# Two-layer latent/context network with hyena convolution, differential attention and FFN

A Trainium2 kernel in Tile, and a series of changes to it. Each change is traced through the code, then its result is given.

The kernel runs two layers over 512 latent and 256 context tokens; each layer joins a hyena convolution branch, a two-map attention branch and a pooling branch through sigmoid gates, and then applies a gated FFN. Most matrix products run on the tensor engine in three passes over hi/lo float32r splits, with weights streamed through the rotating `wr`, `wh` and `wl` buffers and sums held in the PSUM tags `x` and `d`. The scalar engine does copies, squares and table functions, the vector engine does the elementwise work, and the sync queue issues the loads and stores. Each phase opens a pool whose tags have fixed slot counts. Dependencies between traced instructions, the order in which the code first writes the tiles of one tag, and the return of a slot after its last read or write all order the work.

## The kernel

This version passes the check below. Parts that the changes do not touch are left out, as marked.

~~~python
import math
from contextlib import ExitStack
import numpy as np
import concourse.bass as bass
import concourse.tile as tile
from concourse import mybir
from concourse._compat import with_exitstack
F32 = mybir.dt.float32
F32R = mybir.dt.float32r
AF = mybir.ActivationFunctionType
ALU = mybir.AluOpType
AX = mybir.AxisListType
P = 128
D = 1024
L = 512
C = 256
T = L + C
KD = 8
FH = 22
HEADS = 4
EPS = 1e-6
WIN = (2, 4, 8, 16)
PADC = 8
MAGIC = 12582912.0
INV2PI = 0.15915494309189535
PI_LO = 3.1415925
# ... lines 27 to 30 left out
NCOL = 121
FFN_PARTS = ((6, 6, 5, 5), (8, 7, 7))
GF = (((1, 1, 0), (0, 1, 1)) * 3 + ((1, 1, 1), (1, 2, 2)), ((2, 1, 2), (2, 1, 2), (2, 1, 2), (2, 2, 2)))
# ... lines 34 to 93 left out
def layouts(inp):
# ... lines 95 to 108 left out
    def tiles(w, n):
        k, m = w.shape[1] // P, w.shape[2] // n
        return np.ascontiguousarray(w.reshape(-1, k, P, m, n).transpose(0, 3, 2, 1, 4)).reshape(-1, m, P, k * n)
    d["w_mod_first"] = tiles(inp["w_mod"][0:1, :, 0:2 * D], P)
    d["w_in"] = tiles(inp["w_in"], P)
    d["w_out"] = tiles(inp["w_out"], P)
    d["w_ffn_in"] = tiles(inp["w_ffn_in"], P)
    d["w_ffn_out"] = tiles(inp["w_ffn_out"], P)
    for n in ("w_attn_o", "w_pool_o", "w_hy_o"):
        d[n] = tiles(inp[n], 2 * P)
    for n in ("x", "ctx", "w_mod", "lam_qk", "w_pool", "hf_w1", "hf_w2", "hf_w3", "hy_bias", "final_g"):
        d[n] = np.ascontiguousarray(inp[n])
    return d
@with_exitstack
def build(ctx: ExitStack, tc: tile.TileContext, io: dict, out: bass.AP, dbg=None):
    nc = tc.nc
    V, A, PE, SP, G = nc.vector, nc.scalar, nc.tensor, nc.sync, nc.gpsimd
    cst = ctx.enter_context(tc.tile_pool(name="cst", bufs=1))
    sm = ctx.enter_context(tc.tile_pool(name="sm", bufs=4))
    wp = ctx.enter_context(tc.tile_pool(name="wp", bufs=2))
    keep = ctx.enter_context(tc.tile_pool(name="keep", bufs=1))
    dr = ctx.enter_context(tc.tile_pool(name="dr", bufs=1, space=bass.MemoryType.DRAM))
    uid = [0]
    def nm(s):
        uid[0] += 1
        return f"{s}{uid[0]}"
    ph = {}
    def phase(name, **tags):
        st = ExitStack()
        ph["pool"] = st.enter_context(tc.tile_pool(name=name, bufs=1, reuse_waits="tile"))
        ph["tags"] = tags
        return st
    def PT(tag, n, shape, dt=F32):
        size, cnt = ph["tags"][tag]
        assert int(np.prod(shape[1:])) * 4 <= size, (tag, n, shape)
        return ph["pool"].tile(shape, dt, tag=tag, name=nm(n), bufs=cnt)
    def TA(n, dt=F32R, shape=None):
        return keep.tile(shape or [P, T], dt, tag="a", name=nm(n), bufs=16)
    def TH(n, dt=F32):
        return keep.tile([P, T], dt, tag="h", name=nm(n), bufs=8)
    def TP(n, dt=F32, shape=None):
        return PT("p", n, shape or [P, min(ph["tags"]["p"][0] // 4, T)], dt)
    def TB(n, dt=F32, shape=None):
        return PT("b", n, shape or [P, 512], dt)
    def FB(tag, n, dt=F32, shape=None):
        return PT(tag if tag in ph["tags"] else "b", n, shape or [P, 512], dt)
    def SM(n, w, bufs=4):
        return sm.tile([P, w], F32, tag=f"sm{w}x{bufs}", name=nm(n), bufs=bufs)
    def CT(n, shape, dt=F32):
        return cst.tile(shape, dt, tag=n, name=n)
    ps = {}
    def open_psum(layer):
        st = ExitStack()
        ps["pool"] = st.enter_context(tc.tile_pool(name=f"ps{layer}", bufs=4, space=bass.MemoryType.PSUM))
        ps["layer"] = layer
        return st
    def PX(n="x"):
        return ps["pool"].tile([P, 512], F32, tag="x", name=nm(n), bufs=4)
    LAT, CTX = (0, L), (L, C)
    HALF = ((0, 256), (256, 256))
    class Acc:
        def __init__(self, rng):
            self.rng = rng
            if ps["layer"] == 0:
                t = ps["pool"].tile([P, 1024], F32, tag="d", name=nm("d"), bufs=2)
                self.aps = [t[:, c:c + n] for c, n in rng]
                end = rng[-1][0] + rng[-1][1]
                self.whole = [(t[:, rng[0][0]:end], rng[0][0], end - rng[0][0])]
            else:
                t = ps["pool"].tile([P, 512], F32, tag="d", name=nm("d"), bufs=4)
                self.aps = [t[:, c:c + n] if c < L else PX("dx")[:, 0:n] for c, n in rng]
                self.whole = [(a, c, n) for a, (c, n) in zip(self.aps, rng)]
        def segs(self):
            return [(a, c, n) for a, (c, n) in zip(self.aps, self.rng)]
        def pieces(self):
            return self.whole
    def split_to(hi, lo, src):
        A.copy(hi, src)
        V.tensor_tensor(out=lo, in0=src, in1=hi.bitcast(F32), op=ALU.subtract)
    ahead = [0]
    def units(src, K, mts, xs, rng, evict):
        per = 2 if K <= 4 else 1
        def step(m):
            n = K * per * P
            raw = wp.tile([P, 1024], F32, tag="wr", name=nm("wr"), bufs=3)
            SP.dma_start(out=raw[:, 0:n], in_=src(m))
            wh = wp.tile([P, 1024], F32R, tag="wh", name=nm("wh"), bufs=2)
            wl = wp.tile([P, 1024], F32R, tag="wl", name=nm("wl"), bufs=2)
            with tc.high_priority(offset=ahead[0]):
                split_to(wh[:, 0:n], wl[:, 0:n], raw[:, 0:n])
            x = xs() if callable(xs) else xs
            for j in range(per):
                acc = Acc(rng)
                for k in range(K):
                    for pi, (w, xi) in enumerate(((wh, 0), (wh, 1), (wl, 0))):
                        c0 = (k * per + j) * P
                        for o, c, nn in acc.segs():
                            PE.matmul(o, w[:, c0:c0 + P], x[k][xi][:, c:c + nn],
                                      start=(k == 0 and pi == 0), stop=(k == K - 1 and pi == 2))
                evict(m + j, acc)
        return [lambda m=m: step(m) for m in mts]
    def rstd(src, n, inv_n, name):
        t = SM(name + "t", n)
        V.tensor_scalar(out=t[:], in0=src, scalar1=inv_n, scalar2=EPS, op0=ALU.mult, op1=ALU.add)
        s = SM(name + "s", n)
        A.activation(s[:], t[:], AF.Sqrt)
        r = SM(name + "r", n)
        V.reciprocal(r[:], s[:])
        q = SM(name + "q", n)
        V.tensor_tensor(out=q[:], in0=r[:], in1=r[:], op=ALU.mult)
        V.tensor_tensor(out=q[:], in0=q[:], in1=t[:], op=ALU.mult)
        V.tensor_scalar(out=q[:], in0=q[:], scalar1=-0.5, scalar2=1.5, op0=ALU.mult, op1=ALU.add)
        r2 = SM(name + "z", n)
        V.tensor_tensor(out=r2[:], in0=r[:], in1=q[:], op=ALU.mult)
        return r2
    def spread(r, j0, n):
        dg = TB("dg")
        for j in range(n):
            V.tensor_scalar(out=dg[:, j * P:(j + 1) * P], in0=ident[:], scalar1=r[:, j0 + j:j0 + j + 1],
                            scalar2=None, op0=ALU.mult)
        o = PX("sp")
        PE.matmul(o[:, 0:n * P], ones[:], dg[:, 0:n * P], start=True, stop=True)
        return o[:, 0:n * P]
    def sumsq_add(st, hk, c0, n):
        cs = slice(c0, c0 + n)
        if c0 not in st:
            st[c0] = keep.tile([P, L], F32, tag="ssq", name=nm("ssq"), bufs=2)
            A.activation(st[c0][:, 0:n], hk[:, cs], AF.Square)
        else:
            sq = TB("sq")
            A.activation(sq[:, 0:n], hk[:, cs], AF.Square)
            V.tensor_tensor(out=st[c0][:, 0:n], in0=st[c0][:, 0:n], in1=sq[:, 0:n], op=ALU.add)
    def stats(src, n):
        o = PX("st")
        for j in range(n):
            PE.matmul(o[:, j:j + 1], src[:, j * P:(j + 1) * P], ones[:, 0:1], start=True, stop=True)
        return o[:, 0:n]
    def norm_range(hs, st, rng, g, sh, a):
        c0, n = rng
        s = 0 if c0 < L else 1
# ... lines 249 to 251 left out
        for k in range(KD):
            if len(a) <= k:
                a.append((TA("ah"), TA("al")))
            hi, lo = a[k]
            t = TB("nt")
            V.scalar_tensor_tensor(out=t[:, 0:n], in0=hs[k][:, cs], scalar=g[s][:, k:k + 1], in1=b,
                                   op0=ALU.mult, op1=ALU.mult)
            A.activation(hi[:, cs], t[:, 0:n], AF.Identity, bias=sh[s][:, k:k + 1])
            V.scalar_tensor_tensor(out=lo[:, cs], in0=t[:, 0:n], scalar=sh[s][:, k:k + 1],
                                   in1=hi[:, cs].bitcast(F32), op0=ALU.add, op1=ALU.subtract)
    cols = [CT(f"cols{l}", [P, NCOL]) for l in range(2)]
    mods = [CT(f"mod{l}", [P, 48, 2]) for l in range(2)]
    cact = CT("cact", [P, 8, 2])
    def first_norm(hs, more):
        o = PX("mo")
        ov = o[:, 0:16].rearrange("p (m v) -> p m v", v=2)
        acc = [[TB("ma") for _ in range(2)] for _ in range(2)]
        big = PT("kl", "xt", [P, 3, 1024])
        xt = [big[:, i] for i in range(3)] + [PT("u", "xt", [P, 1024])[:] for _ in range(2)]
        xt.append(PT("kc", "xt", [P, 1024])[:])
        ss = SM("ss", 24)
        sr = SM("sr", 6)
        for i in range(8):
            if i == 2:
                for j in range(6):
                    src = io["x"][0, j * P:(j + 1) * P] if j < 4 else io["ctx"][0, (j - 4) * P:(j - 3) * P]
                    SP.dma_start(out=xt[j], in_=src)
            hv = [TA("wm", F32, [P, 512]) for _ in range(2)]
            for h in range(2):
                SP.dma_start(out=hv[h][:], in_=io["w_mod_first"][0, 8 + i, :, h * 512:(h + 1) * 512])
            src = io["w_mod"][0][i * P:(i + 1) * P, 0:1024]
            if i < 7:
                t = PT("y", "wm", [P, 1024]) if i < 4 else wp.tile([P, 1024], F32, tag="wr", name=nm("wr"), bufs=3)
                SP.dma_start(out=t[:], in_=src)
                rows = [t[:, 0:512], t[:, 512:1024]]
            else:
                rows = [PT("mh", "wm", [P, 512])[:] for _ in range(2)]
                for h in range(2):
                    SP.dma_start(out=rows[h], in_=src[:, h * 512:(h + 1) * 512])
            for k in range(8):
                PE.matmul(ov[:, i, :], hv[k // 4][:, (k % 4) * P:(k % 4 + 1) * P], cact[:, k, :],
                          start=(k == 0), stop=(k == 7))
            for v in range(2):
                for h in range(2):
                    if i == 0:
                        V.tensor_scalar(out=acc[v][h][:], in0=rows[h], scalar1=cact[:, i, v:v + 1], scalar2=None,
                                        op0=ALU.mult)
                    else:
                        V.scalar_tensor_tensor(out=acc[v][h][:], in0=rows[h], scalar=cact[:, i, v:v + 1],
                                               in1=acc[v][h][:], op0=ALU.mult, op1=ALU.add)
            if i == 2:
                for j in range(6):
                    sq = ps["pool"].tile([P, 1024], F32, tag="d", name=nm("d"), bufs=2)
                    for q in range(4):
                        qs = slice(q * 256, q * 256 + 256)
                        A.activation(sq[:, qs], xt[j][:, qs], AF.Square, accum_out=ss[:, j * 4 + q:j * 4 + q + 1])
            if i == 2:
                V.tensor_reduce(out=sr[:], in_=ss[:].rearrange("p (j q) -> p j q", q=4), axis=AX.X, op=ALU.add)
                r = rstd(sr[:], 6, 1.0 / D, "n")
                for j in range(6):
                    V.tensor_scalar(out=xt[j], in0=xt[j], scalar1=r[:, j:j + 1], scalar2=None, op0=ALU.mult)
                for k in range(8):
                    tp = Acc([LAT, CTX])
                    for j in range(6):
                        ap, c0, _ = tp.segs()[j // 4]
                        PE.transpose(ap[:, j * P - c0:(j + 1) * P - c0], xt[j][:, k * P:(k + 1) * P], ident[:])
                    for ap, c0, n in tp.pieces():
                        A.copy(hs[k][:, c0:c0 + n], ap)
        for v in range(2):
            for m in range(8):
                PE.matmul(o[:, 16 + v * 8 + m:17 + v * 8 + m], acc[v][m // 4][:, (m % 4) * P:(m % 4 + 1) * P],
                          ones[:, 0:1], start=True, stop=True)
        for v in range(2):
            V.tensor_tensor(out=mods[0][:, 8:16, v], in0=ov[:, :, v], in1=cols[0][:, R_BM + 8:R_BM + 16],
                            op=ALU.add)
            V.tensor_tensor(out=mods[0][:, 0:8, v], in0=o[:, 16 + v * 8:24 + v * 8],
                            in1=cols[0][:, R_BM:R_BM + 8], op=ALU.add)
        g, sh = norm_cols(0, 0, 2)
        a = []
        for k in range(8):
            hi, lo = TA("ah"), TA("al")
            for s, (c0, n) in enumerate((LAT, CTX)):
                cs = slice(c0, c0 + n)
                A.activation(hi[:, cs], hs[k][:, cs], AF.Identity, scale=g[s][:, k:k + 1], bias=sh[s][:, k:k + 1])
# ... lines 336 to 368 left out
    def step():
        while background:
            try:
                whole[0], cost = next(background[0])
                return cost
            except StopIteration:
                background.pop(0)
        return None
    def pump(n=1):
        while n > 0:
            c = step()
            if c is None:
                return
            n -= c
    def settle():
        while not whole[0]:
            step()
    def finish(n=0):
        while len(background) > n and step() is not None:
            pass
    def norm_cols(l, which, nv):
# ... lines 390 to 392 left out
        for v in range(nv):
            t = CT(nm(f"g{l}{which}{v}"), [P, 8])
            V.scalar_tensor_tensor(out=t[:], in0=mods[l][:, sc * 8:sc * 8 + 8, v], scalar=1.0,
                                   in1=cols[l][:, r:r + 8], op0=ALU.add, op1=ALU.mult)
            s = CT(nm(f"s{l}{which}{v}"), [P, 8])
            V.tensor_copy(s[:], mods[l][:, (sc - 1) * 8:sc * 8, v])
            g.append(t)
            sh.append(s)
        return g, sh
    HY0 = dict(fm=(3072, 4), mh=(3072, 2), b=(2048, 10), y=(4096, 4), w=(4096, 1), u=(6144, 2),
               kl=(14336, 1), kc=(6144, 1))
    HY1 = dict(fm=(2048, 4), b=(2048, 13), y=(4096, 4), u=(6144, 2), kl=(14336, 2))
    psum = open_psum(0)
    pst = phase("hyena0", **HY0)
    SP.dma_start(out=cact[:], in_=io["cc"])
    SP.dma_start(out=cols[0][:], in_=io["cols"][0])
    ident = CT("ident", [P, P])
    SP.dma_start(out=ident[:], in_=io["ident"])
    ones = CT("ones", [P, P])
    V.memset(ones[:], 1.0)
    A.activation(cact[:], cact[:], AF.Silu)
    dfth, dftl, idfth, idftl = (CT(n, [P, 2, P], F32R) for n in ("dfth", "dftl", "idfth", "idftl"))
    idft = CT("idft", [P, 2, P])
    sgn = CT("sgn", [P, 2])
    def transforms():
        dft = TB("dftraw")
        SP.dma_start(out=dft[:, 0:256], in_=io["dft"].rearrange("p r f -> p (r f)"))
        SP.dma_start(out=idft[:], in_=io["idft"])
        SP.dma_start(out=sgn[:], in_=io["sgn"])
        split_to(dfth[:].rearrange("p r f -> p (r f)"), dftl[:].rearrange("p r f -> p (r f)"), dft[:, 0:256])
        split_to(idfth[:], idftl[:], idft[:])
    def sin_of(dst, src, b, f):
        w = src.shape[1]
        x, t = FB("fx", "sx")[:, 0:w], FB("fx", "sn")[:, 0:w]
        V.tensor_scalar(out=x, in0=src, scalar1=b, scalar2=f, op0=ALU.add, op1=ALU.mult)
        V.tensor_scalar(out=t, in0=x, scalar1=INV2PI, scalar2=MAGIC, op0=ALU.mult, op1=ALU.add)
        V.tensor_scalar(out=t, in0=t, scalar1=-MAGIC, scalar2=None, op0=ALU.add)
        for cc in (C1, C2, C3):
            V.scalar_tensor_tensor(out=x, in0=t, scalar=-cc, in1=x, op0=ALU.mult, op1=ALU.add)
        V.tensor_scalar(out=x, in0=x, scalar1=PI_LO, scalar2=-PI_LO, op0=ALU.min, op1=ALU.max)
        A.activation(dst, x, AF.Sin)
    def mlp_steps(l, res):
        W = T if l == 0 else L
        rng = [LAT, CTX] if l == 0 else [LAT]
        z = [FB("fx", "z", F32, [P, W]) if l else PT("fm", "z", [P, W]) for _ in range(2)]
        for d in range(2):
            SP.dma_start(out=z[d][0:33, 0:W], in_=io["zt"][:, d, 0:W])
        w12 = FB("fx", "w12", shape=[P, 2, 64])
        SP.dma_start(out=w12[0:33, 0, :], in_=io["hf_w1"][l])
        SP.dma_start(out=w12[0:64, 1, :], in_=io["hf_w2"][l])
        SP.dma_start(out=w12[64:128, 1, :], in_=io["hf_w2"][l])
        w3 = PT("w", "w3", [P, 2, 512])
        cl = cols[l]
        yield False, 0
        h = z
        for i in range(2):
            acc = [(PX("ml")[:, 0:n], c0, n) for c0, n in rng]
            for d in range(2):
                rs = slice(64 * d, 64 * d + 64)
                ks = rs if i else slice(0, 33)
                for o, c0, nn in acc:
                    PE.matmul(o[rs, :], w12[ks, i, :], h[d][ks, c0:c0 + nn], start=True, stop=True)
            hn = FB("fx", "fh", F32, [P, W]) if l else PT("fm", "fh", [P, W])
            for o, c0, nn in acc:
                sin_of(hn[:, c0:c0 + nn], o, cl[:, R_HF + 2 * i:R_HF + 1 + 2 * i],
                       cl[:, R_HF + 1 + 2 * i:R_HF + 2 + 2 * i])
            h = [hn, hn]
            if i == 0:
                for d in range(2):
                    SP.dma_start(out=w3[64 * d:64 * d + 64].rearrange("p o c -> p (o c)"),
                                 in_=io["hf_w3"][l][:, d * 1024:(d + 1) * 1024])
            yield False, 5
        hh, hl = PT("mh", "fhh", [P, W], F32R), PT("mh", "fhl", [P, W], F32R)
        res.append((hh, hl, w3))
        split_to(hh[:, 0:W], hl[:, 0:W], h[0][:, 0:W])
        yield False, 1
    def w3_cols(mlp, cg):
        w = FB("fl", "w3s", F32R, [P, 2, 2, P])
        src = mlp[2][:, :, cg * P:(cg + 1) * P]
        A.copy(w[:, 0], src)
        V.tensor_tensor(out=w[:, 1], in0=src, in1=w[:, 0].bitcast(F32), op=ALU.subtract)
        return w
    def filter_steps(l, mlp, cg, lat, rinv, seg_out):
        hh, hl, _ = mlp
        w3 = w3_cols(mlp, cg)
        nb = 4 if lat else 2
        base = 0 if lat else L
        q0 = 0 if lat else 4
        cc = slice(cg * P, cg * P + P)
# ... lines 482 to 484 left out
        G = {}
        def seg(dl, cur, cb, pr, pb):
            K, done = seg_out(dl + nb - 1)
            for r in range(2):
                V.scalar_tensor_tensor(
                    out=K[:, :, r, :],
                    in0=cur[1 - r][:, cb * 256:cb * 256 + 256].rearrange("p (o c) -> p o c", o=2),
                    scalar=sgn[:, r:r + 1],
                    in1=pr[r][:, pb * 256:pb * 256 + 256].rearrange("p (o c) -> p o c", o=2),
                    op0=ALU.mult, op1=ALU.add)
            done()
# ... lines 496 to 553 left out
    def spectra(l, mlp, cg, lat):
        rinv = SM("rinv", 2, bufs=8)
        K = PT("kl" if lat else "kc", "K", [P, 7 if lat else 3, 2, 2, P])
        for _ in filter_steps(l, mlp, cg, lat, rinv[:], lambda i: (K[:, i], lambda: None)):
            pass
        return K, rinv
    rinv1 = CT("rinv1", [P, 4, 2])
    ksp = dr.tile([4, P, 7, 512], F32, name="ksp")
    def spectra_steps():
        res = []
        yield from mlp_steps(1, res)
        def place(cg, i):
            t = FB("fx", "K", F32, [P, 2, 2, P])
            return t, lambda: SP.dma_start(out=ksp[cg, :, i, :], in_=t[:].rearrange("p o r c -> p (o r c)"))
        for cg in range(4):
            yield from filter_steps(1, res[0], cg, True, rinv1[:, cg, :], lambda i, cg=cg: place(cg, i))
        yield True, 0
    def forward(vh, vl, nb):
        u = PT("u", "U", [P, 3, nb, P])
        w = nb * P
# ... lines 574 to 597 left out
    class Conv:
        def __init__(self, l, mlp, cg, lat):
            self.l, self.mlp, self.cg, self.lat = l, mlp, cg, lat
            self.nb = 4 if lat else 2
            self.w = self.nb * P
            self.base = 0 if lat else L
            self.ready = False
        def filt(self):
            if not self.ready:
                if self.l:
                    self.K, self.rinv = PT("kl", "K", [P, 7, 2, 2, P]), rinv1[:, self.cg, :]
                    SP.dma_start(out=self.K[:].rearrange("p i o r c -> p (i o r c)"),
                                 in_=ksp[self.cg].rearrange("p i f -> p (i f)"))
                else:
                    self.K, self.rinv = spectra(self.l, self.mlp[0], self.cg, self.lat)
                self.ready = True
        def start(self, v, x1, x2):
# ... lines 615 to 627 left out
            self.U = forward(vh, vl, nb)
        def first(self):
            self.y = spectral(self.K, 0, self.U, self.nb)
        def middle(self):
# ... lines 632 to 645 left out
        def second(self):
            nb, w = self.nb, self.w
            ds = slice(self.base, self.base + w)
            y = spectral(self.K, 1, self.U, nb)
            o = PX("yo")
            for i in range(nb):
                for r in range(2):
                    PE.matmul(o[:, i * P:(i + 1) * P], y[:, i, r, :], idft[:, r, :], start=(r == 0), stop=(r == 1))
            V.scalar_tensor_tensor(out=self.x2[:, ds], in0=o[:, 0:w], scalar=self.rinv[:, 1:2],
                                   in1=self.x2[:, ds], op0=ALU.mult, op1=ALU.mult)
    swap = list(range(16, 32)) + list(range(0, 16))
    def layer(l, a, hs, pst, prepare):
        last = l == 1
        cx = not last
        W = T if cx else L
# ... lines 661 to 667 left out
        if l:
            hsp = dr.tile([KD, P, T], F32, name=f"hsp{l}")
# ... lines 670 to 673 left out
        ysp = dr.tile([4, P, T], F32, name=f"ysp{l}")
        gsp = dr.tile([24, P, T], F32, name=f"gsp{l}")
        def gate(mt, acc):
            g = TP("gt") if "p" in ph["tags"] else TH("gt")
            for o, c0, nn in acc.pieces():
                A.activation(g[:, c0:c0 + nn], o, AF.Sigmoid)
            SP.dma_start(out=gsp[mt - 28, :, 0:W], in_=g[:, 0:W])
        gates = units(win, 8, range(28, 52), a, rng, gate)
        def fill(n):
            for _ in range(n):
                if gates:
                    gates.pop(0)()
        fm = {}
        def short(mt, acc):
            j = mt - 16
            y = TH("x2") if j >= 8 else PT("fm", "fm", [P, W])
            for o, c0, nn in acc.pieces():
                A.activation(y[:, c0:c0 + nn], o, AF.Identity, scale=cl[:, R_WS + 12 + j:R_WS + 13 + j],
                             bias=cl[:, R_BS + j:R_BS + j + 1])
            for tap, (a0, b0) in ((0, (1, 0)), (24, (0, 1))):
                for o, c0, nn in acc.segs():
                    V.scalar_tensor_tensor(out=y[:, c0 + a0:c0 + nn - b0], in0=o[:, b0:nn - a0],
                                           scalar=cl[:, R_WS + tap + j:R_WS + tap + j + 1],
                                           in1=y[:, c0 + a0:c0 + nn - b0], op0=ALU.mult, op1=ALU.add)
            fm[j] = y
        def hin(cg):
            for u in units(win, 8, [16 + cg, 20 + cg, 24 + cg], a, rng, short):
                u()
        hin(0)
        ahead[0] = 3000
        prepare(mlp)
        convs[0].filt()
        fill(GF0[l])
        convs[0].start(fm[0], fm[4], fm[8])
        for i, u in enumerate(convs):
            nxt = convs[i + 1] if i + 1 < len(convs) else None
            u.first()
            fill(GF[l][i][0])
            u.middle()
            if nxt:
                nxt.filt()
                if nxt.cg != u.cg:
                    hin(nxt.cg)
                nxt.start(fm[nxt.cg], fm[4 + nxt.cg], fm[8 + nxt.cg])
            fill(GF[l][i][1])
            u.second()
            if nxt is None or nxt.cg != u.cg:
                SP.dma_start(out=ysp[u.cg, :, 0:W], in_=u.x2[:, 0:W])
            fill(GF[l][i][2])
        pst.close()
        pst = phase(f"att{l}", qz=(4 * W, 4), kv=(4 * T, 8), aw=(4 * T, 4), pp=(4 * (W + 24), 5), at=(2048, 6),
                    b=(2048, 6 if cx else 11), rope=(2048, 2), pw=(512, 3))
        rope = [PT("rope", "rope", [P, L]) for _ in range(2)]
        for i in range(2):
            SP.dma_start(out=rope[i][:], in_=io["rope"][:, i, :])
        qkv = [{} for _ in range(HEADS)]
        qz = [[PT("qz", "qz", [P, W], F32R) for _ in range(2)] for _ in range(2)]
        for m in range(2):
            for t in qz[m]:
                G.memset(t[64 - 64 * m:128 - 64 * m, :].bitcast(F32), 0.0)
        def roped(mt, acc):
            segs = acc.segs()
            o = segs[0][0]
            sw, t1 = TB("sw"), TB("rt")
            V.stream_shuffle(out=sw[:], in_=o, mask=swap)
            V.tensor_tensor(out=sw[:], in0=sw[:], in1=rope[1][:], op=ALU.mult)
            V.tensor_tensor(out=t1[:], in0=o, in1=rope[0][:], op=ALU.mult)
            V.tensor_tensor(out=t1[:], in0=t1[:], in1=sw[:], op=ALU.add)
            src = [(t1, 0, L)] + ([(segs[1][0], L, C)] if len(segs) > 1 else [])
            if mt < 4:
                for t, c0, n in src:
                    for m in range(2):
                        rs = slice(64 * m, 64 * m + 64)
                        split_to(qz[m][0][rs, c0:c0 + n], qz[m][1][rs, c0:c0 + n], t[rs, 0:n])
            else:
                hi, lo = PT("kv", "kh", [P, T], F32R), PT("kv", "kl", [P, T], F32R)
                for t, c0, n in src:
                    split_to(hi[:, c0:c0 + n], lo[:, c0:c0 + n], t[:, 0:n])
                qkv[mt % 4]["k"] = (hi, lo)
        def vtok(mt, acc):
            hi, lo = PT("kv", "vth", [P, T], F32R), PT("kv", "vtl", [P, T], F32R)
            for v, c0, n in acc.segs():
                vf = TB("vf")
                A.copy(vf[:, 0:n], v)
                o = PX("vtp")
                for j in range(n // P):
                    PE.transpose(o[:, j * P:(j + 1) * P], vf[:, j * P:(j + 1) * P], ident[:])
                split_to(hi[:, c0:c0 + n], lo[:, c0:c0 + n], o[:, 0:n])
            qkv[mt % 4]["v"] = (hi, lo)
        def qkv_units(h):
            return (units(win, 8, [8 + h], a, [LAT, CTX], vtok) + units(win, 8, [4 + h], a, [LAT, CTX], roped)
                    + units(win, 8, [h], a, rng, roped))
        def weights(h, q0, lat):
            kh, kl = qkv[h]["k"]
            qs = slice(q0, q0 + P)
            sl = [PX("s"), PX("s")] if lat else None
            sct = PX("sc")
            scs = [sct[:, m * 256:m * 256 + 256] for m in range(2)]
            for m in range(2):
                qh, ql = qz[m]
                for pi, (x, y) in enumerate(((qh, kh), (qh, kl), (ql, kh))):
                    kw = dict(start=(pi == 0), stop=(pi == 2))
                    if lat:
                        PE.matmul(sl[m][:], x[:, qs], y[:, 0:L], **kw)
                    PE.matmul(scs[m], x[:, qs], y[:, L:T], **kw)
            mx = SM("mx", 8, bufs=6)
            V.tensor_reduce(out=mx[:, 0:2], in_=sct[:].rearrange("p (m k) -> p m k", m=2), axis=AX.X, op=ALU.max)
            if lat:
                for m in range(2):
                    V.tensor_reduce(out=mx[:, 2 + m:3 + m], in_=sl[m][:], axis=AX.X, op=ALU.max)
                V.tensor_tensor(out=mx[:, 0:2], in0=mx[:, 0:2], in1=mx[:, 2:4], op=ALU.max)
            V.tensor_scalar(out=mx[:, 4:6], in0=mx[:, 0:2], scalar1=-0.125, scalar2=None, op0=ALU.mult)
            su = SM("su", 8, bufs=6)
            ec = TB("ec")
            el = []
            for m in range(2):
                A.activation(ec[:, m * 256:m * 256 + 256], scs[m], AF.Exp, scale=0.125, bias=mx[:, 4 + m:5 + m],
                             accum_out=su[:, m:m + 1])
                if lat:
                    e = TB("el")
                    A.activation(e[:], sl[m][:], AF.Exp, scale=0.125, bias=mx[:, 4 + m:5 + m],
                                 accum_out=su[:, 2 + m:3 + m])
                    el.append(e)
            if lat:
                V.tensor_tensor(out=su[:, 0:2], in0=su[:, 0:2], in1=su[:, 2:4], op=ALU.add)
            V.reciprocal(su[:, 4:6], su[:, 0:2])
            V.tensor_tensor(out=su[:, 6:7], in0=su[:, 5:6], in1=nlam[:, l:l + 1], op=ALU.mult)
            aw = PT("aw", "aw", [P, T])
            for e0, e1, c0, nn in (([(el[0][:], el[1][:], 0, L)] if lat else [])
                                   + [(ec[:, 0:256], ec[:, 256:512], L, C)]):
                A.activation(aw[:, c0:c0 + nn], e0, AF.Copy, scale=su[:, 4:5])
                V.scalar_tensor_tensor(out=aw[:, c0:c0 + nn], in0=e1, scalar=su[:, 6:7],
                                       in1=aw[:, c0:c0 + nn], op0=ALU.mult, op1=ALU.add)
            return aw
        def values(h, aws, q0, ot):
            lat = q0 < L
            vh, vl = qkv[h]["v"]
            kts = list(range(6)) if lat else [4, 5]
            ats = []
            for kt in kts[::2]:
                o = PX("at")
                for j in range(2):
                    for i in range(2):
                        c = (j * 2 + i) * P
                        PE.transpose(o[:, c:c + P], aws[i][:, (kt + j) * P:(kt + j + 1) * P], ident[:])
                ah, al = PT("at", "ath", [P, 512], F32R), PT("at", "atl", [P, 512], F32R)
                split_to(ah[:], al[:], o[:])
                ats += [(ah, al, 0), (ah, al, 256)]
            o = PX("av")
            n = 0
            for kt, (ah, al, c) in zip(kts, ats):
                ks = slice(kt * P, (kt + 1) * P)
                for x, y in ((vh, ah), (vh, al), (vl, ah)):
                    PE.matmul(o[:, 0:256], x[:, ks], y[:, c:c + 256], start=(n == 0), stop=(n == 3 * len(kts) - 1))
                    n += 1
            A.copy(ot[:, q0:q0 + 256], o[:, 0:256])
        def sub_stats(ot):
            o = PX("st")
            for c0, n in rng:
                sq = TB("osq")
                A.activation(sq[:, 0:n], ot[:, c0:c0 + n], AF.Square)
                for j in range(n // P):
                    PE.matmul(o[:, c0 // P + j:c0 // P + j + 1], sq[:, j * P:(j + 1) * P], ones[:, 0:1],
                              start=True, stop=True)
            return rstd(o[:, 0:W // P], W // P, 1.0 / P, "o")
        def sub_norm(ot, r):
            for c0, n in rng:
                b = spread(r, c0 // P, n // P)
                cs = slice(c0, c0 + n)
                V.scalar_tensor_tensor(out=ot[:, cs], in0=ot[:, cs], scalar=subg[:, l:l + 1], in1=b,
                                       op0=ALU.mult, op1=ALU.mult)
        LP = PADC + L + PADC
        PB = LP + C + PADC
        mixed = []
        def pool(mt, acc):
            g = mt - 12
            u, n1, n2 = (PT("pp", "pu", [P, PB if cx else LP]) for _ in range(3))
# ... lines 851 to 885 left out
            for o, c0, nn in ac.pieces():
                A.activation(mx[:, c0:c0 + nn], o, AF.Copy, scale=cl[:, R_PS + g:R_PS + g + 1])
            mixed.append(mx)
        oraw = []
        for u in qkv_units(0):
            u()
        left = []
        for h in range(HEADS):
            dense = units(win, 8, [12 + h], a, rng, pool)
            dense += qkv_units(h + 1) if h + 1 < HEADS else gates
            def fill(n=1):
                for _ in range(n):
                    if dense:
                        dense.pop(0)()
            def rest(n):
                while left and left[0][0] <= n:
                    left.pop(0)[1]()
            ot = TH("ot")
            oraw.append(ot)
            aws = [weights(h, i * P, True) for i in range(2)]
            fill()
            rest(0)
            aws += [weights(h, i * P, True) for i in range(2, 4)]
            fill()
            values(h, aws[0:2], 0, ot)
            rest(1)
            if cx:
                awc = [weights(h, L + i * P, False) for i in range(2)]
            fill(2)
            values(h, aws[2:4], 256, ot)
            rest(2)
            r = {}
            if cx:
                left.append((0, lambda h=h, awc=awc, ot=ot: values(h, awc, L, ot)))
            left.append((0, lambda ot=ot, r=r: r.update(r=sub_stats(ot))))
            left.append((1, lambda ot=ot, r=r: sub_norm(ot, r["r"])))
        fill(9)
        rest(9)
        settle()
        pst.close()
        pw = T if cx else L
        pst = phase(f"mrg{l}", p=(4 * pw, 26 if cx else 38), b=(2048, 6))
        def split_all(ts):
            res = []
            for t in ts:
                hi, lo = TP("sh", F32R), TP("sl", F32R)
                split_to(hi[:, 0:W], lo[:, 0:W], t[:, 0:W])
                res.append((hi, lo))
            return res
        mg = {}
        if cx:
            for n in (2, 3, 4):
                background.append(mod_steps(0, n, 2))
        def gated(i, acc):
            g = TP("gl")
            SP.dma_start(out=g[:, 0:W], in_=gsp[i, :, 0:W])
            for o, c0, nn in acc.pieces():
                V.tensor_tensor(out=g[:, c0:c0 + nn], in0=o, in1=g[:, c0:c0 + nn], op=ALU.mult)
            return g
        def ev_p(d, acc):
            mg[d] = gated(8 + d, acc)
        def ev_a(d, acc):
            g = gated(d, acc)
            V.tensor_tensor(out=mg[d][:, 0:W], in0=mg[d][:, 0:W], in1=g[:, 0:W], op=ALU.add)
        ms = {}
        def ev_y(d, acc):
            g = gated(16 + d, acc)
            V.tensor_tensor(out=g[:, 0:W], in0=mg[d][:, 0:W], in1=g[:, 0:W], op=ALU.add)
            hi, lo = TA("gh"), TA("gl2")
            split_to(hi[:, 0:W], lo[:, 0:W], g[:, 0:W])
            ms[d] = (hi, lo)
        def branch(name, ts, ev):
            xs = split_all(ts)
            for u in units(lambda m: io[name][l, m // 2], 4, range(0, 8, 2), xs, rng, ev):
                u()
                pump(2)
# ... lines 962 to 977 left out
        def ev_out(d, acc):
            for o, c0, nn in acc.segs():
                if d not in h2:
                    h2[d] = TH("h")
                    SP.dma_start(out=h2[d][:, 0:W], in_=hsp[d, :, 0:W])
                cs = slice(c0, c0 + nn)
                s = 0 if c0 < L else 1
                V.scalar_tensor_tensor(out=h2[d][:, cs], in0=o, scalar=mods[l][:, 16 + d, s:s + 1],
                                       in1=h2[d][:, cs], op0=ALU.mult, op1=ALU.add)
                sumsq_add(st2, h2[d], c0, nn)
# ... lines 988 to 1006 left out
        def ev_gate(f, acc):
            if f not in sg:
                sg[f] = TP("si")
            for o, c0, nn in acc.pieces():
                A.activation(sg[f][:, c0:c0 + nn], o, AF.Silu)
        def ev_up(mt, acc):
            f = mt - FH
            if f not in hid:
                hid[f] = (TP("hh", F32R), TP("hl", F32R))
            hi, lo = hid[f]
            for o, c0, nn in acc.pieces():
                cs = slice(c0, c0 + nn)
                V.tensor_tensor(out=sg[f][:, cs], in0=o, in1=sg[f][:, cs], op=ALU.mult)
                split_to(hi[:, cs], lo[:, cs], sg[f][:, cs])
        def ffn_in(f, r, n=3):
            wsrc = lambda m: io["w_ffn_in"][l, m]
            for u in units(wsrc, 8, [f], a, r, ev_gate) + units(wsrc, 8, [FH + f], a, r, ev_up):
                u()
                pump(n)
# ... lines 1026 to 1035 left out
            def ev_h(d, acc):
                for o, c0, nn in acc.segs():
                    cs = slice(c0, c0 + nn)
                    s = 0 if c0 < L else 1
                    V.scalar_tensor_tensor(out=hs[d][:, cs], in0=o, scalar=mods[l][:, 40 + d, s:s + 1],
                                           in1=hs[d][:, cs], op0=ALU.mult, op1=ALU.add)
                    if final:
                        sumsq_add(st3, hs[d], c0, nn)
# ... lines 1044 to 1056 left out
    gb = []
    def finish_out(hs, st, r):
        c0, n = r
        if not gb:
            for i in range(2):
                gb.append(TB("gb"))
                SP.dma_start(out=gb[i][:], in_=io["final_g"][i * 512:(i + 1) * 512].partition_broadcast(P))
        rr = rstd(stats(st[c0], n // P), n // P, 1.0 / D, "f")
        for j in range(n // P):
            for hf in range(2):
                o = PX("fo")
                for k in range(4):
                    PE.transpose(o[:, k * P:(k + 1) * P], hs[hf * 4 + k][:, c0 + j * P:c0 + (j + 1) * P], ident[:])
                t = TB("fo")
                V.scalar_tensor_tensor(out=t[:], in0=o[:], scalar=rr[:, j:j + 1],
                                       in1=gb[hf][:], op0=ALU.mult, op1=ALU.mult)
                SP.dma_start(out=out[0, c0 + j * P:c0 + (j + 1) * P, hf * 512:(hf + 1) * 512], in_=t[:])
    res = []
    mlp0 = mlp_steps(0, res)
    next(mlp0)
    hs = [TH("h") for _ in range(KD)]
    a0 = first_norm(hs, mlp0)
    transforms()
    def first_filters(mlp):
        for _ in mlp0:
            pass
        mlp.extend(res)
    edge = CT("edge", [P, 4, 2, 8])
    SP.dma_start(out=edge[:], in_=io["edge"].rearrange("p (g s i) -> p g s i", g=4, s=2))
    SP.dma_start(out=cols[1][:], in_=io["cols"][1])
    lrow = TB("lrow", shape=[1, 2, 4, 64])
    SP.dma_start(out=lrow[:], in_=io["lam_qk"].rearrange("(o l) q d -> o l q d", o=1))
    lam_p = TB("lamp", shape=[1, 4, 64])
    lr = lrow[:].rearrange("o l (a b) d -> o (l a) b d", b=2)
    V.tensor_tensor(out=lam_p[:], in0=lr[:, :, 0, :], in1=lr[:, :, 1, :], op=ALU.mult)
    lam_s = CT("lams", [1, 8])
    V.tensor_reduce(out=lam_s[:, 0:4], in_=lam_p[:], axis=AX.X, op=ALU.add)
    A.activation(lam_s[:, 4:8], lam_s[:, 0:4], AF.Exp)
    lam_init = [0.8 - 0.6 * math.exp(-0.3 * l) for l in range(2)]
# ... lines 1096 to 1117 left out
_OUT = (1, L, D)
def kernel(**inputs):
# ... lines 1120 to 1125 left out
    for n, a in data.items():
        arrays[f"in_{n}_dram"] = a
        io[n] = nc.dram_tensor(f"in_{n}_dram", a.shape, mybir.dt.from_np(a.dtype), kind="ExternalInput").ap()
    out = nc.dram_tensor("out_0_dram", _OUT, F32, kind="ExternalOutput").ap()
# ... lines 1130 to 1134 left out
~~~

## The check

Each version is built for the chip and then run in the instruction-level simulator with its race detector on. The run must end, and the outputs must be finite and agree with the reference within bounds. A version can fail by a data race (a PSUM bank conflict among them), a semaphore race, a deadlock, NaN or inf, wrong values, a read of memory that it has not written, or a refusal by the build. The simulator fills memory that was never written with NaN and refuses most reads of bytes that still belong to an earlier tile. Tile gives a tile its slot at its first write; tiles of one tag take their slots in the order in which the code first writes them, while other ready work may be reordered; a deadlock over slots is found when the kernel is built.

## Change 1, to the kernel above

~~~diff
--- before.py
+++ after.py
@@ -185,7 +185,6 @@
     def split_to(hi, lo, src):
         A.copy(hi, src)
         V.tensor_tensor(out=lo, in0=src, in1=hi.bitcast(F32), op=ALU.subtract)
-    ahead = [0]
     def units(src, K, mts, xs, rng, evict):
         per = 2 if K <= 4 else 1
         def step(m):
@@ -194,7 +193,7 @@
             SP.dma_start(out=raw[:, 0:n], in_=src(m))
             wh = wp.tile([P, 1024], F32R, tag="wh", name=nm("wh"), bufs=2)
             wl = wp.tile([P, 1024], F32R, tag="wl", name=nm("wl"), bufs=2)
-            with tc.high_priority(offset=ahead[0]):
+            with tc.high_priority(offset=3000):
                 split_to(wh[:, 0:n], wl[:, 0:n], raw[:, 0:n])
             x = xs() if callable(xs) else xs
             for j in range(per):
@@ -269,11 +268,10 @@
         big = PT("kl", "xt", [P, 3, 1024])
         xt = [big[:, i] for i in range(3)] + [PT("u", "xt", [P, 1024])[:] for _ in range(2)]
         xt.append(PT("kc", "xt", [P, 1024])[:])
-        ss = SM("ss", 24)
-        sr = SM("sr", 6)
+        ss = SM("ss", 6)
         for i in range(8):
-            if i == 2:
-                for j in range(6):
+            if i < 3:
+                for j in (2 * i, 2 * i + 1):
                     src = io["x"][0, j * P:(j + 1) * P] if j < 4 else io["ctx"][0, (j - 4) * P:(j - 3) * P]
                     SP.dma_start(out=xt[j], in_=src)
             hv = [TA("wm", F32, [P, 512]) for _ in range(2)]
@@ -299,15 +297,12 @@
                     else:
                         V.scalar_tensor_tensor(out=acc[v][h][:], in0=rows[h], scalar=cact[:, i, v:v + 1],
                                                in1=acc[v][h][:], op0=ALU.mult, op1=ALU.add)
+            if i < 3:
+                for j in (2 * i, 2 * i + 1):
+                    sq = ps["pool"].tile([P, 1024], F32, tag="d", name=nm("d"), bufs=2)
+                    A.activation(sq[:], xt[j], AF.Square, accum_out=ss[:, j:j + 1])
             if i == 2:
-                for j in range(6):
-                    sq = ps["pool"].tile([P, 1024], F32, tag="d", name=nm("d"), bufs=2)
-                    for q in range(4):
-                        qs = slice(q * 256, q * 256 + 256)
-                        A.activation(sq[:, qs], xt[j][:, qs], AF.Square, accum_out=ss[:, j * 4 + q:j * 4 + q + 1])
-            if i == 2:
-                V.tensor_reduce(out=sr[:], in_=ss[:].rearrange("p (j q) -> p j q", q=4), axis=AX.X, op=ALU.add)
-                r = rstd(sr[:], 6, 1.0 / D, "n")
+                r = rstd(ss[:], 6, 1.0 / D, "n")
                 for j in range(6):
                     V.tensor_scalar(out=xt[j], in0=xt[j], scalar1=r[:, j:j + 1], scalar2=None, op0=ALU.mult)
                 for k in range(8):
@@ -317,6 +312,8 @@
                         PE.transpose(ap[:, j * P - c0:(j + 1) * P - c0], xt[j][:, k * P:(k + 1) * P], ident[:])
                     for ap, c0, n in tp.pieces():
                         A.copy(hs[k][:, c0:c0 + n], ap)
+            if i in (3, 5):
+                next(more)
         for v in range(2):
             for m in range(8):
                 PE.matmul(o[:, 16 + v * 8 + m:17 + v * 8 + m], acc[v][m // 4][:, (m % 4) * P:(m % 4 + 1) * P],
@@ -442,6 +439,9 @@
         SP.dma_start(out=w12[0:64, 1, :], in_=io["hf_w2"][l])
         SP.dma_start(out=w12[64:128, 1, :], in_=io["hf_w2"][l])
         w3 = PT("w", "w3", [P, 2, 512])
+        for d in range(2):
+            SP.dma_start(out=w3[64 * d:64 * d + 64].rearrange("p o c -> p (o c)"),
+                         in_=io["hf_w3"][l][:, d * 1024:(d + 1) * 1024])
         cl = cols[l]
         yield False, 0
         h = z
@@ -457,10 +457,6 @@
                 sin_of(hn[:, c0:c0 + nn], o, cl[:, R_HF + 2 * i:R_HF + 1 + 2 * i],
                        cl[:, R_HF + 1 + 2 * i:R_HF + 2 + 2 * i])
             h = [hn, hn]
-            if i == 0:
-                for d in range(2):
-                    SP.dma_start(out=w3[64 * d:64 * d + 64].rearrange("p o c -> p (o c)"),
-                                 in_=io["hf_w3"][l][:, d * 1024:(d + 1) * 1024])
             yield False, 5
         hh, hl = PT("mh", "fhh", [P, W], F32R), PT("mh", "fhl", [P, W], F32R)
         res.append((hh, hl, w3))
@@ -700,7 +696,6 @@
             for u in units(win, 8, [16 + cg, 20 + cg, 24 + cg], a, rng, short):
                 u()
         hin(0)
-        ahead[0] = 3000
         prepare(mlp)
         convs[0].filt()
         fill(GF0[l])
~~~

The change splits weights at offset 3000 throughout, spreads the `xt` loads and whole-row Squares over three iterations, loads `w3` earlier, and advances `mlp0` twice inside `first_norm`. Two things are to be checked: whether the `b`, `fm` and `x` slots suffice while `acc`, `w12` and `o` are live, and whether one Square over the 1024-column `sq` leaves each row's full sum in `ss`.

`w12` takes one of ten `b` slots and `acc` four. `sin_of` takes two per segment, four per step, which makes nine; the first step's four come back after their `AF.Sin`, which waits for nothing in the second step. In `fm`, `z` takes two and the two `hn` tiles the other two. In `x`, `o` keeps one of four and each step takes a pair; the second pair reuses a slot that the first `tensor_scalar` of `sin_of` has read. No release needs a later tile, so the slots suffice.

`xt[j]` is 1024 columns wide, which is `D`, and `(2 * i, 2 * i + 1)` for `i < 3` covers 0 to 5 once, each loaded in its own iteration. The Trainium skill's page "ScalarE activation tables: per-element evaluation and per-set limits" states that the accumulator output adds the fp32 results along the free dimension. One Square therefore leaves a full row sum in `ss[:, j:j + 1]`. `sq` spans two banks; two of them and four `x` banks make eight. `rstd(ss[:], 6, 1.0 / D, "n")` follows all six writers of `ss`.

Verdict: it passes the check.

Result: the version passed the check.

## Change 2, on top of change 1

~~~diff
--- before.py
+++ after.py
@@ -261,59 +261,49 @@
     cols = [CT(f"cols{l}", [P, NCOL]) for l in range(2)]
     mods = [CT(f"mod{l}", [P, 48, 2]) for l in range(2)]
     cact = CT("cact", [P, 8, 2])
-    def first_norm(hs, more):
+    def first_norm(hs):
         o = PX("mo")
         ov = o[:, 0:16].rearrange("p (m v) -> p m v", v=2)
         acc = [[TB("ma") for _ in range(2)] for _ in range(2)]
-        big = PT("kl", "xt", [P, 3, 1024])
-        xt = [big[:, i] for i in range(3)] + [PT("u", "xt", [P, 1024])[:] for _ in range(2)]
-        xt.append(PT("kc", "xt", [P, 1024])[:])
-        ss = SM("ss", 6)
+        st, sp = {}, {}
         for i in range(8):
-            if i < 3:
-                for j in (2 * i, 2 * i + 1):
-                    src = io["x"][0, j * P:(j + 1) * P] if j < 4 else io["ctx"][0, (j - 4) * P:(j - 3) * P]
-                    SP.dma_start(out=xt[j], in_=src)
             hv = [TA("wm", F32, [P, 512]) for _ in range(2)]
             for h in range(2):
                 SP.dma_start(out=hv[h][:], in_=io["w_mod_first"][0, 8 + i, :, h * 512:(h + 1) * 512])
-            src = io["w_mod"][0][i * P:(i + 1) * P, 0:1024]
-            if i < 7:
-                t = PT("y", "wm", [P, 1024]) if i < 4 else wp.tile([P, 1024], F32, tag="wr", name=nm("wr"), bufs=3)
-                SP.dma_start(out=t[:], in_=src)
-                rows = [t[:, 0:512], t[:, 512:1024]]
+            if i < 4:
+                t = PT("y", "wm", [P, 1024])
+            elif i < 7:
+                t = wp.tile([P, 1024], F32, tag="wr", name=nm("wr"), bufs=3)
             else:
-                rows = [PT("mh", "wm", [P, 512])[:] for _ in range(2)]
-                for h in range(2):
-                    SP.dma_start(out=rows[h], in_=src[:, h * 512:(h + 1) * 512])
+                t = PT("u", "wm", [P, 1024])
+            SP.dma_start(out=t[:], in_=io["w_mod"][0][i * P:(i + 1) * P, 0:1024])
+            if i < 4:
+                for k in (2 * i, 2 * i + 1):
+                    SP.dma_start(out=hs[k][:], in_=io["ht"][k])
             for k in range(8):
                 PE.matmul(ov[:, i, :], hv[k // 4][:, (k % 4) * P:(k % 4 + 1) * P], cact[:, k, :],
                           start=(k == 0), stop=(k == 7))
             for v in range(2):
                 for h in range(2):
+                    src = t[:, h * 512:(h + 1) * 512]
                     if i == 0:
-                        V.tensor_scalar(out=acc[v][h][:], in0=rows[h], scalar1=cact[:, i, v:v + 1], scalar2=None,
+                        V.tensor_scalar(out=acc[v][h][:], in0=src, scalar1=cact[:, i, v:v + 1], scalar2=None,
                                         op0=ALU.mult)
                     else:
-                        V.scalar_tensor_tensor(out=acc[v][h][:], in0=rows[h], scalar=cact[:, i, v:v + 1],
+                        V.scalar_tensor_tensor(out=acc[v][h][:], in0=src, scalar=cact[:, i, v:v + 1],
                                                in1=acc[v][h][:], op0=ALU.mult, op1=ALU.add)
-            if i < 3:
-                for j in (2 * i, 2 * i + 1):
-                    sq = ps["pool"].tile([P, 1024], F32, tag="d", name=nm("d"), bufs=2)
-                    A.activation(sq[:], xt[j], AF.Square, accum_out=ss[:, j:j + 1])
-            if i == 2:
-                r = rstd(ss[:], 6, 1.0 / D, "n")
-                for j in range(6):
-                    V.tensor_scalar(out=xt[j], in0=xt[j], scalar1=r[:, j:j + 1], scalar2=None, op0=ALU.mult)
+            if i < 4:
+                for k in (2 * i, 2 * i + 1):
+                    for c0, n in (LAT, CTX):
+                        sumsq_add(st, hs[k], c0, n)
+            elif i == 4:
+                for c0, n in (LAT, CTX):
+                    r = rstd(stats(st[c0], n // P), n // P, 1.0 / D, "n")
+                    sp[c0] = spread(r, 0, n // P)
+            elif i < 7:
+                c0, n = (LAT, CTX)[i - 5]
                 for k in range(8):
-                    tp = Acc([LAT, CTX])
-                    for j in range(6):
-                        ap, c0, _ = tp.segs()[j // 4]
-                        PE.transpose(ap[:, j * P - c0:(j + 1) * P - c0], xt[j][:, k * P:(k + 1) * P], ident[:])
-                    for ap, c0, n in tp.pieces():
-                        A.copy(hs[k][:, c0:c0 + n], ap)
-            if i in (3, 5):
-                next(more)
+                    V.tensor_tensor(out=hs[k][:, c0:c0 + n], in0=hs[k][:, c0:c0 + n], in1=sp[c0], op=ALU.mult)
         for v in range(2):
             for m in range(8):
                 PE.matmul(o[:, 16 + v * 8 + m:17 + v * 8 + m], acc[v][m // 4][:, (m % 4) * P:(m % 4 + 1) * P],
@@ -442,11 +432,16 @@
         for d in range(2):
             SP.dma_start(out=w3[64 * d:64 * d + 64].rearrange("p o c -> p (o c)"),
                          in_=io["hf_w3"][l][:, d * 1024:(d + 1) * 1024])
+        hh, hl = PT("mh", "fhh", [P, W], F32R), PT("mh", "fhl", [P, W], F32R)
+        res.append((hh, hl, w3))
         cl = cols[l]
-        yield False, 0
+        def out():
+            if l:
+                return [(PX("ml")[:], 0, L)]
+            return Acc(rng).segs()
         h = z
         for i in range(2):
-            acc = [(PX("ml")[:, 0:n], c0, n) for c0, n in rng]
+            acc = out()
             for d in range(2):
                 rs = slice(64 * d, 64 * d + 64)
                 ks = rs if i else slice(0, 33)
@@ -458,8 +453,6 @@
                        cl[:, R_HF + 1 + 2 * i:R_HF + 2 + 2 * i])
             h = [hn, hn]
             yield False, 5
-        hh, hl = PT("mh", "fhh", [P, W], F32R), PT("mh", "fhl", [P, W], F32R)
-        res.append((hh, hl, w3))
         split_to(hh[:, 0:W], hl[:, 0:W], h[0][:, 0:W])
         yield False, 1
     def w3_cols(mlp, cg):
@@ -1066,16 +1059,12 @@
                 V.scalar_tensor_tensor(out=t[:], in0=o[:], scalar=rr[:, j:j + 1],
                                        in1=gb[hf][:], op0=ALU.mult, op1=ALU.mult)
                 SP.dma_start(out=out[0, c0 + j * P:c0 + (j + 1) * P, hf * 512:(hf + 1) * 512], in_=t[:])
-    res = []
-    mlp0 = mlp_steps(0, res)
-    next(mlp0)
     hs = [TH("h") for _ in range(KD)]
-    a0 = first_norm(hs, mlp0)
-    transforms()
+    a0 = first_norm(hs)
     def first_filters(mlp):
-        for _ in mlp0:
+        for _ in mlp_steps(0, mlp):
             pass
-        mlp.extend(res)
+        transforms()
     edge = CT("edge", [P, 4, 2, 8])
     SP.dma_start(out=edge[:], in_=io["edge"].rearrange("p (g s i) -> p g s i", g=4, s=2))
     SP.dma_start(out=cols[1][:], in_=io["cols"][1])
~~~

The change loads `hs` from `io["ht"]`, normalises it in place with `sumsq_add`, `stats` and `spread`, and runs `mlp_steps` and `transforms` after `first_norm`. Two things are to be checked: whether the four `x` slots suffice for `o`, both `stats` outputs and both `sp` tiles, and whether `hh`, `hl`, `w3` and the `transforms` tables are written before the filter code reads them.

Tag `x` has four slots, and `o` keeps one until `mods[0]` is formed. At `i == 4` the latent range takes an `st` and an `sp` tile, and the context range a second `st`, which makes four. The context `sp` is the fifth and takes the slot of the first `st`, whose reader is the opening `tensor_scalar` of `rstd`; that needs only the `stats` matmuls. The `sp` tiles are read at `i` 5 and 6, each as the one PSUM input of a `tensor_tensor`, the limit that the Trainium skill's page "PSUM — Partial Sum Buffer" sets. Five tiles pass through four slots without a circle.

`res.append((hh, hl, w3))` only names tiles. Both DMAs into `w3` stand above it, and `split_to(hh[:, 0:W], hl[:, 0:W], h[0][:, 0:W])` is traced before the generator ends. `first_filters` exhausts the generator and then calls `transforms()`, whose DMAs and two `split_to` calls write the tables. In `layer`, `prepare(mlp)` stands before `convs[0].filt()`, which uses `self.mlp[0]`. Every filter read is traced behind its writer and depends on it.

Verdict: it passes the check.

Result: the version passed the check.

## Change 3, to the kernel above

~~~diff
--- before.py
+++ after.py
@@ -137,6 +137,8 @@
         st = ExitStack()
         ph["pool"] = st.enter_context(tc.tile_pool(name=name, bufs=1, reuse_waits="tile"))
         ph["tags"] = tags
+        for t, (size, cnt) in tags.items():
+            ph["pool"].tile([P, size // 4], F32, tag=t, name=nm("first"), bufs=cnt)
         return st
     def PT(tag, n, shape, dt=F32):
         size, cnt = ph["tags"][tag]
@@ -272,7 +274,7 @@
         ss = SM("ss", 24)
         sr = SM("sr", 6)
         for i in range(8):
-            if i == 2:
+            if i == 0:
                 for j in range(6):
                     src = io["x"][0, j * P:(j + 1) * P] if j < 4 else io["ctx"][0, (j - 4) * P:(j - 3) * P]
                     SP.dma_start(out=xt[j], in_=src)
@@ -299,13 +301,13 @@
                     else:
                         V.scalar_tensor_tensor(out=acc[v][h][:], in0=rows[h], scalar=cact[:, i, v:v + 1],
                                                in1=acc[v][h][:], op0=ALU.mult, op1=ALU.add)
-            if i == 2:
+            if i == 0:
                 for j in range(6):
                     sq = ps["pool"].tile([P, 1024], F32, tag="d", name=nm("d"), bufs=2)
                     for q in range(4):
                         qs = slice(q * 256, q * 256 + 256)
                         A.activation(sq[:, qs], xt[j][:, qs], AF.Square, accum_out=ss[:, j * 4 + q:j * 4 + q + 1])
-            if i == 2:
+            if i == 0:
                 V.tensor_reduce(out=sr[:], in_=ss[:].rearrange("p (j q) -> p j q", q=4), axis=AX.X, op=ALU.add)
                 r = rstd(sr[:], 6, 1.0 / D, "n")
                 for j in range(6):
@@ -399,9 +401,9 @@
             g.append(t)
             sh.append(s)
         return g, sh
-    HY0 = dict(fm=(3072, 4), mh=(3072, 2), b=(2048, 10), y=(4096, 4), w=(4096, 1), u=(6144, 2),
-               kl=(14336, 1), kc=(6144, 1))
-    HY1 = dict(fm=(2048, 4), b=(2048, 13), y=(4096, 4), u=(6144, 2), kl=(14336, 2))
+    HY0 = dict(kc=(6144, 1), mh=(3072, 2), w=(4096, 1), fm=(3072, 4), kl=(14336, 1), u=(6144, 2), b=(2048, 10),
+               y=(4096, 4))
+    HY1 = dict(fm=(2048, 4), kl=(14336, 2), u=(6144, 2), b=(2048, 13), y=(4096, 4))
     psum = open_psum(0)
     pst = phase("hyena0", **HY0)
     SP.dma_start(out=cact[:], in_=io["cc"])
@@ -721,8 +723,8 @@
                 SP.dma_start(out=ysp[u.cg, :, 0:W], in_=u.x2[:, 0:W])
             fill(GF[l][i][2])
         pst.close()
-        pst = phase(f"att{l}", qz=(4 * W, 4), kv=(4 * T, 8), aw=(4 * T, 4), pp=(4 * (W + 24), 5), at=(2048, 6),
-                    b=(2048, 6 if cx else 11), rope=(2048, 2), pw=(512, 3))
+        pst = phase(f"att{l}", rope=(2048, 2), bv=(2048, 3), kv=(4 * T, 8), qz=(4 * W, 4), pw=(512, 3),
+                    b=(2048, 3 if cx else 7), aw=(4 * T, 4), pp=(4 * (W + 24), 5), at=(2048, 6))
         rope = [PT("rope", "rope", [P, L]) for _ in range(2)]
         for i in range(2):
             SP.dma_start(out=rope[i][:], in_=io["rope"][:, i, :])
@@ -805,9 +807,7 @@
                 V.scalar_tensor_tensor(out=aw[:, c0:c0 + nn], in0=e1, scalar=su[:, 6:7],
                                        in1=aw[:, c0:c0 + nn], op0=ALU.mult, op1=ALU.add)
             return aw
-        def values(h, aws, q0, ot):
-            lat = q0 < L
-            vh, vl = qkv[h]["v"]
+        def turn(aws, lat):
             kts = list(range(6)) if lat else [4, 5]
             ats = []
             for kt in kts[::2]:
@@ -819,6 +819,10 @@
                 ah, al = PT("at", "ath", [P, 512], F32R), PT("at", "atl", [P, 512], F32R)
                 split_to(ah[:], al[:], o[:])
                 ats += [(ah, al, 0), (ah, al, 256)]
+            return ats
+        def values(h, ats, q0, ot):
+            kts = list(range(6)) if q0 < L else [4, 5]
+            vh, vl = qkv[h]["v"]
             o = PX("av")
             n = 0
             for kt, (ah, al, c) in zip(kts, ats):
@@ -828,10 +832,15 @@
                     n += 1
             A.copy(ot[:, q0:q0 + 256], o[:, 0:256])
         def sub_stats(ot):
+            sqs = []
+            for c0, n in rng:
+                sq = keep.tile([P, L], F32, tag="ssq", name=nm("osq"), bufs=2)
+                A.activation(sq[:, 0:n], ot[:, c0:c0 + n], AF.Square)
+                sqs.append((sq, c0, n))
+            return sqs
+        def sub_rstd(sqs):
             o = PX("st")
-            for c0, n in rng:
-                sq = TB("osq")
-                A.activation(sq[:, 0:n], ot[:, c0:c0 + n], AF.Square)
+            for sq, c0, n in sqs:
                 for j in range(n // P):
                     PE.matmul(o[:, c0 // P + j:c0 // P + j + 1], sq[:, j * P:(j + 1) * P], ones[:, 0:1],
                               start=True, stop=True)
@@ -897,30 +906,40 @@
                 for _ in range(n):
                     if dense:
                         dense.pop(0)()
-            def rest(n):
-                while left and left[0][0] <= n:
-                    left.pop(0)[1]()
+            def rest():
+                if left:
+                    left.pop(0)()
             ot = TH("ot")
             oraw.append(ot)
+            m = {}
             aws = [weights(h, i * P, True) for i in range(2)]
+            rest()
             fill()
-            rest(0)
+            rest()
             aws += [weights(h, i * P, True) for i in range(2, 4)]
+            m["a"] = turn(aws[0:2], True)
             fill()
-            values(h, aws[0:2], 0, ot)
-            rest(1)
-            if cx:
-                awc = [weights(h, L + i * P, False) for i in range(2)]
-            fill(2)
-            values(h, aws[2:4], 256, ot)
-            rest(2)
-            r = {}
-            if cx:
-                left.append((0, lambda h=h, awc=awc, ot=ot: values(h, awc, L, ot)))
-            left.append((0, lambda ot=ot, r=r: r.update(r=sub_stats(ot))))
-            left.append((1, lambda ot=ot, r=r: sub_norm(ot, r["r"])))
-        fill(9)
-        rest(9)
+            rest()
+            values(h, m["a"], 0, ot)
+            awc = [weights(h, L + i * P, False) for i in range(2)] if cx else None
+            fill()
+            m["b"] = turn(aws[2:4], True)
+            rest()
+            fill()
+            values(h, m["b"], 256, ot)
+            def tail_turn(m=m, awc=awc):
+                if awc:
+                    m["c"] = turn(awc, False)
+            def tail_values(h=h, m=m, ot=ot):
+                if "c" in m:
+                    values(h, m["c"], L, ot)
+                m["sq"] = sub_stats(ot)
+            def tail_rstd(m=m):
+                m["r"] = sub_rstd(m["sq"])
+            left += [tail_turn, tail_values, tail_rstd, lambda m=m, ot=ot: sub_norm(ot, m["r"])]
+        while left or dense:
+            rest()
+            fill()
         settle()
         pst.close()
         pw = T if cx else L
~~~

The change declares one tile per tag in `phase`, reorders tags, normalises `xt` at the first iteration, and splits attention's `values` into `turn` and `values` with deferred tails. Two things are to be checked: whether three `b` slots in `att0` serve `weights`, `roped`, `vtok` and `spread` without a circular wait, and whether `aw`, `at`, `kv` and `qz` tiles are reused only after their last deferred reader.

In `att0` a latent `weights` holds `ec` and two `el` until `aw` is formed: three `b` tiles. `roped` holds `sw` and `t1`, `vtok` one `vf` per segment, `spread` one `dg`. Each is read to its end inside its own call, and the `x` tiles those reads need are taken in code order. The squares that live from `tail_values` to `tail_rstd`, across two `weights` calls, sit in the two `ssq` slots. Three `b` slots serve. The tiles declared in `phase` are never written, so they take no slot.

Four `rest()` calls per head run the previous head's four tails. Of four `aw` slots, `awc` takes two freed by `turn(aws[0:2], True)`; the next head starts on the two freed by `turn(aws[2:4], True)`, and `tail_turn` frees `awc` before its second pair. A latent `turn` fills six `at` slots, and the `values` that empties them precedes the next `turn`. `kv` holds two heads of four tiles; `tail_values` is the second `rest()`, ahead of the second `fill()`, which runs `vtok`. The fourth `fill()` rewrites `qz` behind the head's last `weights`. Each reuse follows its last reader.

Verdict: it passes the check.

Result: the version passed the check.

## Change 4, on top of change 3

~~~diff
--- before.py
+++ after.py
@@ -401,9 +401,9 @@
             g.append(t)
             sh.append(s)
         return g, sh
-    HY0 = dict(kc=(6144, 1), mh=(3072, 2), w=(4096, 1), fm=(3072, 4), kl=(14336, 1), u=(6144, 2), b=(2048, 10),
-               y=(4096, 4))
-    HY1 = dict(fm=(2048, 4), kl=(14336, 2), u=(6144, 2), b=(2048, 13), y=(4096, 4))
+    HY0 = dict(fm=(3072, 4), mh=(3072, 2), b=(2048, 10), y=(4096, 4), w=(4096, 1), u=(6144, 2),
+               kl=(14336, 1), kc=(6144, 1))
+    HY1 = dict(fm=(2048, 4), b=(2048, 13), y=(4096, 4), u=(6144, 2), kl=(14336, 2))
     psum = open_psum(0)
     pst = phase("hyena0", **HY0)
     SP.dma_start(out=cact[:], in_=io["cc"])
@@ -444,11 +444,19 @@
         SP.dma_start(out=w12[0:64, 1, :], in_=io["hf_w2"][l])
         SP.dma_start(out=w12[64:128, 1, :], in_=io["hf_w2"][l])
         w3 = PT("w", "w3", [P, 2, 512])
+        for d in range(2):
+            SP.dma_start(out=w3[64 * d:64 * d + 64].rearrange("p o c -> p (o c)"),
+                         in_=io["hf_w3"][l][:, d * 1024:(d + 1) * 1024])
+        hh, hl = PT("mh", "fhh", [P, W], F32R), PT("mh", "fhl", [P, W], F32R)
+        res.append((hh, hl, w3))
         cl = cols[l]
-        yield False, 0
+        def out():
+            if l:
+                return [(PX("ml")[:], 0, L)]
+            return Acc(rng).segs()
         h = z
         for i in range(2):
-            acc = [(PX("ml")[:, 0:n], c0, n) for c0, n in rng]
+            acc = out()
             for d in range(2):
                 rs = slice(64 * d, 64 * d + 64)
                 ks = rs if i else slice(0, 33)
@@ -459,13 +467,7 @@
                 sin_of(hn[:, c0:c0 + nn], o, cl[:, R_HF + 2 * i:R_HF + 1 + 2 * i],
                        cl[:, R_HF + 1 + 2 * i:R_HF + 2 + 2 * i])
             h = [hn, hn]
-            if i == 0:
-                for d in range(2):
-                    SP.dma_start(out=w3[64 * d:64 * d + 64].rearrange("p o c -> p (o c)"),
-                                 in_=io["hf_w3"][l][:, d * 1024:(d + 1) * 1024])
             yield False, 5
-        hh, hl = PT("mh", "fhh", [P, W], F32R), PT("mh", "fhl", [P, W], F32R)
-        res.append((hh, hl, w3))
         split_to(hh[:, 0:W], hl[:, 0:W], h[0][:, 0:W])
         yield False, 1
     def w3_cols(mlp, cg):
@@ -736,7 +738,7 @@
         def roped(mt, acc):
             segs = acc.segs()
             o = segs[0][0]
-            sw, t1 = TB("sw"), TB("rt")
+            sw, t1 = (PT("bv", "rt", [P, L]) for _ in range(2))
             V.stream_shuffle(out=sw[:], in_=o, mask=swap)
             V.tensor_tensor(out=sw[:], in0=sw[:], in1=rope[1][:], op=ALU.mult)
             V.tensor_tensor(out=t1[:], in0=o, in1=rope[0][:], op=ALU.mult)
@@ -755,7 +757,7 @@
         def vtok(mt, acc):
             hi, lo = PT("kv", "vth", [P, T], F32R), PT("kv", "vtl", [P, T], F32R)
             for v, c0, n in acc.segs():
-                vf = TB("vf")
+                vf = PT("bv", "vf", [P, L])
                 A.copy(vf[:, 0:n], v)
                 o = PX("vtp")
                 for j in range(n // P):
~~~

The change restores the hyena tag order, has `mlp_steps` load `w3` and create `hh` and `hl` before its first yield, and moves the temporaries of `roped` and `vtok` to `bv`. Two things are to be checked: whether `first_norm`'s `mh` rows can be written and released before `hh` and `hl` need those slots, and whether three `bv` slots cover every temporary live at once.

`hh` and `hl` come from `PT("mh", ...)` in the first `next(mlp0)`, ahead of `first_norm`, but a slot is taken at the first write. Their first write is `split_to(hh[:, 0:W], hl[:, 0:W], h[0][:, 0:W])`, behind the second `yield False, 5`, which the loop `for _ in mlp0:` in `first_filters` reaches. In between, at `i == 7`, two DMAs write `rows` into both `mh` slots, and four `scalar_tensor_tensor` calls read them with `cact` and `acc`, needing nothing from `mlp0`. The two slots serve `rows` first and then `hh` and `hl`.

`roped` takes two `bv` tiles, `sw` and `t1`; the add is the last reader of `sw`, and `split_to` of `t1`. `vtok` takes one `vf` per segment, two for `[LAT, CTX]`, each read by the transposes into `vtp`. A call thus holds two of three. Those readers wait for `kv`, with eight slots for two heads of four, for `qz`, whose `weights` readers stand earlier, and for `x` in code order. None waits for a later `bv` tile, so three slots cover them.

Verdict: it passes the check.

Result: the version passed the check.

## Change 5, on top of change 1

~~~diff
--- before.py
+++ after.py
@@ -299,7 +299,7 @@
                                                in1=acc[v][h][:], op0=ALU.mult, op1=ALU.add)
             if i < 3:
                 for j in (2 * i, 2 * i + 1):
-                    sq = ps["pool"].tile([P, 1024], F32, tag="d", name=nm("d"), bufs=2)
+                    sq = PT("w", "sq", [P, 1024])
                     A.activation(sq[:], xt[j], AF.Square, accum_out=ss[:, j:j + 1])
             if i == 2:
                 r = rstd(ss[:], 6, 1.0 / D, "n")
~~~

The change places the Square output `sq` of `first_norm` in the SBUF tag `w`, instead of in the PSUM tag `d`. Two things are to be checked: whether the one `w` slot can pass between `w3` and the six `sq` tiles, given what the last reader of `w3` itself waits for, and whether `ss` still receives every row's sum before `rstd` reads it.

`HY0` gives `w` one slot of 4096 bytes, the size of `sq`. `next(mlp0)` precedes `first_norm`, and its DMAs write `w3`, which then holds one of one. The readers of `w3` are the `w3_cols` calls, one per layer-0 `filt()`, and the slot returns after the last. The loop reaches that `nxt.filt()` behind `u.first()` and `u.middle()` of earlier convolutions; its `w3s` falls to tag `b`, which is written in code order. `u.first()` needs `self.K`, and a context `K` needs the one `kc` slot, held by `xt[5]`. The transposes at `i == 2` release `xt[5]`, behind `r = rstd(ss[:], 6, 1.0 / D, "n")`, which needs all six Squares. The first Square needs `sq`, and `sq` needs the slot of `w3`. The circle is closed.

Each Square covers 1024 columns with `accum_out=ss[:, j:j + 1]`, so the arithmetic of a row sum is right. But none of the six `sq` tiles is ever written, `ss` stays empty, and `rstd` never has its input. Slot allocation deadlocks while the kernel is built.

Verdict: it deadlocks.

Result: the version deadlocked.

~~~text
DeadlockException: Deadlock detected!
Tile sq26_144 (needed by I-145, InstActivation from kernel.py::303) is waiting for a slot of tag 'w' of pool 'hyena0' (bufs=1); all of that tag's slots are held by w34_103.
Tile wh116_672 (needed by I-674, InstTensorCopy from kernel.py::186) is waiting for a slot of tag 'wh' of pool 'wp' (bufs=2); all of that tag's slots are held by wh106_550, wh111_611.
Tile wr171_971 (needed by I-972, InstDMACopy from kernel.py::193) is waiting for a slot of tag 'wr' of pool 'wp' (bufs=3); all of that tag's slots are held by wr115_670, wr148_818, wr153_876.
Tile K123_736 (needed by I-771, InstTensorScalarPtr from kernel.py::485) is waiting for a slot of tag 'kc' of pool 'hyena0' (bufs=1); all of that tag's slots are held by xt21_122.
[cut]
~~~
